# A change to a kernel

A Trainium2 kernel in Tile. Each change is traced through the code before it is run; then its result is given, and at the end why.

## The inputs

From the reference program:

~~~python
D_MODEL = 1024
BATCH = 1
SEQ = 512
DEPTH = 2
CHUNK = 64
HEAD_DIM = 64
QBLOCK = 128
ROPE_THETA = 10000.0
EPS = 1e-6
NEG = -1e30
A_HEADS = 8
IDX_HEADS = 4
IDX_DIM = 64
IDX_TOPK_MAX = 256
B_HEADS = 8
B_PAST_CHUNKS = 8
B_REL_CLIP = 256
C_HEADS = 8
D_HEADS = 8
D_KV_HEADS = 2
D_GROUP = D_HEADS // D_KV_HEADS
D_WINDOW = 128
D_WINDOW_CHUNKS = -(-D_WINDOW // CHUNK)
D_FF = 2816
CONV_WIDTH = 3
N_EVEN = (DEPTH + 1) // 2
N_ODD = DEPTH // 2
EVEN_SPLITS = (A_HEADS * HEAD_DIM, A_HEADS * HEAD_DIM, A_HEADS * HEAD_DIM,
               IDX_HEADS * IDX_DIM, IDX_DIM, IDX_HEADS,
               B_HEADS * HEAD_DIM, B_HEADS * HEAD_DIM, B_HEADS * HEAD_DIM)
ODD_SPLITS = (C_HEADS * HEAD_DIM, C_HEADS * HEAD_DIM, C_HEADS * HEAD_DIM, C_HEADS,
              D_HEADS * HEAD_DIM, D_KV_HEADS * HEAD_DIM, D_KV_HEADS * HEAD_DIM)
EVEN_IN = sum(EVEN_SPLITS)
ODD_IN = sum(ODD_SPLITS)
EVEN_OUT = (A_HEADS + B_HEADS) * HEAD_DIM
_drawn_inputs = setup_inputs
def setup_inputs(seed: int = 0) -> dict:
    key = jax.random.key(seed)
    ks = jax.random.split(key, 17)
    f32 = jnp.float32
    nrm = lambda k, shape, s: jax.random.normal(k, shape, f32) * s
    return {
        'x': nrm(ks[0], (BATCH, SEQ, D_MODEL), 1.0),
        'norm_mix_g': 1.0 + nrm(ks[1], (DEPTH, D_MODEL), 0.1),
        'norm_ffn_g': 1.0 + nrm(ks[2], (DEPTH, D_MODEL), 0.1),
        'norm_out_g': 1.0 + nrm(ks[3], (D_MODEL,), 0.1),
        'even_w_in': nrm(ks[4], (N_EVEN, D_MODEL, EVEN_IN), D_MODEL ** -0.5),
        'even_w_out': nrm(ks[5], (N_EVEN, EVEN_OUT, D_MODEL), EVEN_OUT ** -0.5),
        'idx_k_ln_g': 1.0 + nrm(ks[6], (N_EVEN, IDX_DIM), 0.1),
        'idx_k_ln_b': nrm(ks[7], (N_EVEN, IDX_DIM), 0.02),
        'rel_bias': nrm(ks[8], (N_EVEN, B_HEADS, 2 * B_REL_CLIP + 1), 0.5),
        'odd_w_in': nrm(ks[9], (N_ODD, D_MODEL, ODD_IN), D_MODEL ** -0.5),
        'odd_w_out': nrm(ks[10], (N_ODD, ODD_OUT, D_MODEL), ODD_OUT ** -0.5),
        'forget_b': jax.random.uniform(ks[11], (N_ODD, C_HEADS), f32, 1.0, 5.0),
        'sinks': nrm(ks[12], (N_ODD, D_HEADS), 1.0),
        'ffn_w_up': nrm(ks[13], (DEPTH, D_MODEL, 2 * D_FF), D_MODEL ** -0.5),
        'ffn_conv_w': nrm(ks[14], (DEPTH, CONV_WIDTH, 2 * D_FF), CONV_WIDTH ** -0.5),
        'ffn_conv_b': nrm(ks[15], (DEPTH, 2 * D_FF), 0.02),
        'ffn_w_down': nrm(ks[16], (DEPTH, D_FF, D_MODEL), D_FF ** -0.5),
    }
def setup_inputs(seed=0):
    import zlib
    import numpy as np
    out = dict(_drawn_inputs(seed))
    spreads = {}
    factors = {'idx_k_ln_b': 4.264, 'sinks': 8.0}
    for name, (base, spread) in spreads.items():
        noise = np.random.default_rng([zlib.crc32(name.encode()), seed]).standard_normal(out[name].shape)
        drawn = base * np.exp(spread * noise) if base else spread * noise
        out[name] = jnp.asarray(drawn.astype(out[name].dtype))
    for name, factor in factors.items():
        out[name] = (out[name] * factor).astype(out[name].dtype)
    return out
~~~

## The kernel

This version passes the check below. Parts that the changes do not touch are left out, as marked.

~~~python
from contextlib import ExitStack
import numpy as np
import concourse.bass as bass
import concourse.tile as tile
from concourse import mybir
from concourse.masks import make_identity
from concourse._compat import with_exitstack
F32 = mybir.dt.float32
F32R = mybir.dt.float32r
AF = mybir.ActivationFunctionType
OP = mybir.AluOpType
PSUM = bass.MemoryType.PSUM
D = 1024
SEQ = 512
NT = SEQ // 128
KD = D // 128
HD = 64
# ... lines 18 to 20 left out
BIG = 1e30
# ... lines 22 to 32 left out
    for nm in ("A1", "vA", "A2"):
# ... lines 34 to 53 left out
def ffn_plan(layer):
    plan = []
    for j in range(NFF):
        plan.append(("g", layer, j))
        plan.append(("u", layer, j))
    for g in range(NFF):
        plan.append(("w", layer, g))
    return plan
PLAN = stream_plan()
WIDE = [k for k in PLAN if k[0] not in ("i", "d")]
# ... lines 64 to 74 stand in the diff
    nc = tc.nc
    cp = ctx.enter_context(tc.tile_pool(name="const", bufs=1))
    hp = ctx.enter_context(tc.tile_pool(name="resid", bufs=1))
    xp = ctx.enter_context(tc.tile_pool(name="xt", bufs=1))
    wp = ctx.enter_context(tc.tile_pool(name="wts", bufs=4))
# ... lines 80 to 91 stand in the diff
    ident = cp.tile([128, 128], F32, name="ident")
    make_identity(nc, ident)
    ropeC = cp.tile([128, NT, 2, HD], F32, name="ropeC")
    ropeS = cp.tile([128, NT, 2, HD], F32, name="ropeS")
    ones = cp.tile([128, 128], F32, name="ones")
    R = cp.tile([128, SEQ], F32, name="R")
    lfh = cp.tile([128, 2, NT, 8], F32R, name="lfh")
    class Stream:
        def __init__(self):
            self.pos = 0
            self.ready = {}
# ... lines 103 to 111 left out
            raw = wp.tile([128, 1024], F32, name="raw", tag="raw", bufs=2)
            nc.sync.dma_start(raw[:, :w], src)
            hi = wp.tile([128, 1024], F32R, name="whi", tag="whi")
# ... lines 115 to 129 left out
    class Later:
        def __init__(self):
            self.q = []
# ... lines 133 to 141 left out
        def drain(self):
            while self.q:
                self.q.pop(0)[1]()
    later = Later()
    def mm3(o, lh, ll, rh, rl, start, stop):
        nc.tensor.matmul(o, lh, rh, start=start, stop=False)
        nc.tensor.matmul(o, lh, rl, start=False, stop=False)
        nc.tensor.matmul(o, ll, rh, start=False, stop=stop)
    xT = [xp.tile([128, KD, SEQ], F32R, name=f"xT{i}") for i in range(2)]
# ... lines 151 to 154 left out
        nc.scalar.activation(dh, src, AF.Copy, scale=rs[:, t:t + 1])
# ... lines 156 to 158 left out
    def inv_root(dst, v):
        nc.scalar.activation(dst, v, AF.Sqrt, bias=epsc)
        nc.vector.reciprocal(dst, dst)
    nc.vector.memset(ones, 1.0)
    wt = bank("tp")
    for i in range(9):
        nc.tensor.matmul(wt[:, :128], ones, ones, start=i == 0, stop=i == 8)
    hold_ss = {}
    rs = cp.tile([128, NT], F32, name="rs")
# ... lines 168 to 185 stand in the diff
                eng = nc.vector if p == KD // 2 - 1 else nc.gpsimd
                eng.tensor_tensor(a2, a2, sq, OP.add)
        ss = hold_ss["t"] = sp.tile([128, SEQ], F32, name="scr2", tag="scr2", bufs=2)
# ... lines 189 to 196 stand in the diff
    def token_roots():
        pt = bank("tp", (128, NT))
        for t in range(NT):
            nc.tensor.matmul(pt[:, t:t + 1], hold_ss["t"][:, t * 128:(t + 1) * 128], ones[:, 0:1],
                             start=True, stop=True)
        inv_root(rs, pt)
    def roots(t0=0, t1=NT, copy=True):
        n = t1 - t0
        dg = sp.tile([128, NT, 128], F32, name="os", tag="os", bufs=1)
# ... lines 206 to 217 left out
        def __init__(self):
            self.q = []
        def add(self, gens):
            self.q += list(gens)
            return self
        def step(self, n):
            while n > 0 and self.q:
                try:
                    next(self.q[0])
                    n -= 1
                except StopIteration:
                    self.q.pop(0)
        def run(self):
            while self.q:
                self.step(1)
    def run(gen):
        for _ in gen:
            pass
    def tok_group(name, ncol, evac):
        hold = {}
        def piece(t):
            if t == 0:
                hold["w"] = [W.get((name, g), ncol) for g in range(4)]
            ws = hold["w"]
            o = bank("acc")
            for k in range(KD):
                wh, wl = ws[k // 2]
                mm3(o[:, :ncol], xT[0][:, k, t * 128:(t + 1) * 128], xT[1][:, k, t * 128:(t + 1) * 128],
                    wh[:, k % 2, :], wl[:, k % 2, :], k == 0, k == KD - 1)
                if t == NT - 1:
                    W.ahead(min(2, k // 2))
                yield
            later.tick()
            evac(t, o[:, :ncol])
        return [piece(t) for t in range(NT)]
# ... lines 253 to 262 left out
    def chan_mm(o, ws, c0=0, c1=SEQ):
# ... lines 264 to 269 left out
    def rope(src, t, which, dst, nh):
        tmp = sp.tile([128, 2, 8, HD], F32, name="scr", tag="scr")
# ... lines 272 to 287 left out
                    (v2[:, :, :, 32:64], sv[:, :, :, 0:32], s[:, :, :, 32:64])]
        for d, x, y in trip:
            nc.vector.tensor_tensor(d, x, y, OP.mult)
# ... lines 291 to 297 stand in the diff
            if (c // 2) not in hold:
                hold[c // 2] = W.get((name, c // 2), 128)
            return [x[:, 4 * (c % 2):4 * (c % 2) + 4] for x in hold[c // 2]]
        def mm(c, o, ks, c0=0, c1=SEQ):
# ... lines 302 to 311 left out
        def first():
# ... lines 313 to 322 left out
        def piece(c):
            if c % 2 == 0:
                W.ahead(2)
            o = bank("acc")
            yield from mm(c, o, range(4))
            done(c, o)
        return ([first()] if lead else []) + [piece(c) for c in range(KD) if c not in lead]
# ... lines 330 to 391 stand in the diff
            if e == 1:
# ... lines 393 to 422 stand in the diff
        return f
    def chan_pair(mp, qkey, kkey, store):
        def evac(dh, dl, o, f):
            v = sp.tile([128, SEQ], F32, name="os", tag="os", bufs=1)
            nc.vector.scalar_tensor_tensor(v, o, f, R, op0=OP.mult, op1=OP.mult)
            nc.scalar.activation(dh, v, AF.Copy)
            nc.gpsimd.tensor_tensor(dl, v, dh.bitcast(F32), OP.subtract)
        def q():
            qk = mp.tile([128, 2, 2, SEQ], F32R, name="qk", tag="qk", bufs=3)
# ... lines 432 to 437 left out
        def k():
            qk = store["qk"]
# ... lines 440 to 454 left out
    with ExitStack() as st:
        mp = st.enter_context(tc.tile_pool(name="mix0", bufs=1))
        cmask = mp.tile([128, 128], F32, name="cmask")
# ... lines 458 to 462 left out
        iq = mp.tile([128, 2, 2, SEQ], F32R, name="qk", tag="qk", bufs=3)
        ik = mp.tile([128, 2, 2, SEQ], F32R, name="qk", tag="qk", bufs=3)
# ... lines 465 to 478 left out
            qr = sp.tile([128, 6, HD], F32, name="scr2", tag="scr2", bufs=2)
            rope(raw, t, 1, qr[:, 0:5], 5)
            nc.gpsimd.tensor_copy(qr[:, 5], qr[:, 4])
            def turn():
                pt = bank("tp", (128, 4, 128))
                for b in range(3):
                    nc.tensor.transpose(pt[:, b, :], qr[:, 2 * b:2 * b + 2].rearrange("p a d -> p (a d)"), ident)
                ts_ = slice(t * 128, (t + 1) * 128)
                hilo(iq[:, 0, :, ts_], iq[:, 1, :, ts_], pt[:, 0:2])
                hilo(ik[:, 0, 0, ts_], ik[:, 1, 0, ts_], pt[:, 2])
# ... lines 489 to 498 left out
        work = {}
        def idx_scores(i):
# ... lines 501 to 503 left out
            tmp = mp.tile([128, 2, 512], F32, name="P", tag="P", bufs=2)
            for hp in range(2):
# ... lines 506 to 511 left out
                for e in range(2):
                    hh = 2 * hp + e
                    rl = tmp[:, e, :w]
                    nc.scalar.activation(rl, ss_[e], AF.Relu)
                    if hh == 0:
                        nc.vector.tensor_scalar(wk, rl, wi[:, i, 0:1], 0.0, op0=OP.mult, op1=OP.add)
# ... lines 518 to 524 stand in the diff
            vb += 1
            if vb >= 2 and vb < 5:
                if vb == 2:
                    later.drain()
                idx_scores(vb - 1)
        def topk(i):
            wk = work[i]
            for r in range(TOPK // 8):
                m8 = smp.tile([128, 8], F32, name="m8", tag="m8")
                nc.vector.max(m8, wk)
                nc.vector.match_replace(wk, m8, wk, -3e38)
            nc.vector.tensor_scalar(wk, wk, -2e38, BIG, op0=OP.is_gt, op1=OP.mult)
            nc.gpsimd.memset(wk[0:64, 128 * i + 64:128 * i + 128], BIG)
        def bias_b(hh):
            def f():
                T = mp.tile([128, 512], F32, name="T", tag="T", bufs=2)
                nc.sync.dma_start(T, a["relb"][hh])
                nc.gpsimd.tensor_scalar(T, T, -1.0, 1.0, op0=OP.mult, op1=OP.mult)
                nc.gpsimd.memset(T[0:64, 448:512], BIG)
                return [T[:, 384 - 128 * i:512] for i in range(NT)]
            return f
        pairs = [{} for _ in range(8)]
        VA = {}
        qkA = {}
# ... lines 549 to 552 left out
        def evac_A(half):
            def f(t, o):
                if t == 0:
                    for p in range(2):
                        qkA[2 * half + p] = mp.tile([128, 2, 2, SEQ], F32R, name="qk", tag="qk", bufs=3)
                qr = sp.tile([128, 8, HD], F32, name="scr2", tag="scr2", bufs=2)
                rope(o.rearrange("p (a d) -> p a d", a=8), t, slice(0, 2), qr, 8)
                def turn():
                    pt = bank("tp", (128, 2, 2, 128))
                    for b in range(4):
                        nc.tensor.transpose(pt[:, b // 2, b % 2, :],
                                            qr[:, 2 * b:2 * b + 2].rearrange("p a d -> p (a d)"), ident)
                    for p in range(2):
                        qk = qkA[2 * half + p]
                        ts_ = slice(t * 128, (t + 1) * 128)
                        hilo(qk[:, 0, :, ts_], qk[:, 1, :, ts_], pt[:, :, p, :])
                later.push(1, turn)
            return f
        for f in chan_pair(mp, ("qB", 0), ("kB", 0), pairs[0]):
            run(f)
        fill = Fill()
# ... lines 574 to 620 stand in the diff
            fp = st.enter_context(tc.tile_pool(name=f"ffn{layer}", bufs=1))
            cw = fp.tile([128, 192], F32, name="cw")[:, :4 * NC_FF].rearrange("p (a b) -> p a b", b=4)
            nc.sync.dma_start(cw, a["conv"][layer])
            act = [fp.tile([128, 2, SEQ], F32R, name=f"act{j}") for j in range(NFF)]
            def conv(o, c, dst):
                v = fp.tile([128, SEQ], F32, name="ov", tag="ov", bufs=2)
                nc.vector.tensor_tensor(v, o, R, OP.mult)
# ... lines 628 to 639 left out
                tmp = sp.tile([128, 2, SEQ], F32, name="scr", tag="scr")
# ... lines 641 to 674 left out
    def lead_sums(cols):
        pt = sums["t"] = bank("tp", (128, NT))
        for t in range(cols.start // 128, cols.stop // 128):
            nc.tensor.matmul(pt[:, t:t + 1], hold_ss["t"][:, t * 128:(t + 1) * 128], ones[:, 0:1],
                             start=t * 128 == cols.start, stop=False)
# ... lines 680 to 700 stand in the diff
    load_rope()
    with ExitStack() as st:
        mp = st.enter_context(tc.tile_pool(name="mix1", bufs=1))
        fb = cp.tile([128, 8], F32, name="fb")
        nc.sync.dma_start(fb, a["forget_b"].partition_broadcast(128))
        nsink = cp.tile([128, 8], F32, name="nsink")
        sink = cp.tile([128, 8], F32, name="sink")
# ... lines 708 to 712 left out
        nc.gpsimd.affine_select(out=trif, in_=trif, pattern=[[1, SEQ]], compare_op=OP.is_ge, fill=0.0,
                                base=0, channel_multiplier=-1)
        nc.vector.tensor_copy(tri, trif)
        kdT = mp.tile([128, 2, SEQ], F32R, name="kdT")
        VD = mp.tile([128, NT, 2, 2, HD], F32R, name="VD")
# ... lines 718 to 721 left out
            qr = sp.tile([128, 2, HD], F32, name="scr2", tag="scr2", bufs=2)
            rope(o[:, 0:128].rearrange("p (a d) -> p a d", a=2), t, 1, qr, 2)
            def turn():
                pt = bank("tp", (128, 128))
                nc.tensor.transpose(pt, qr.rearrange("p a d -> p (a d)"), ident)
                hilo(kdT[:, 0, t * 128:(t + 1) * 128], kdT[:, 1, t * 128:(t + 1) * 128], pt)
# ... lines 728 to 739 left out
        nc.scalar.activation(e1, e1, AF.Ln, bias=1.0)
# ... lines 741 to 744 left out
        VC = mp.tile([128, NT, 8, 2, HD], F32R, name="VS", tag="VS", bufs=1)
        vC = tok_group("vC", 512, evac_v(VC, 8))
        run(vC[0])
        run(vC[1])
        pf = bank("acc")[:8, :]
        for j in range(NT):
            for b in range(2):
# ... lines 752 to 758 stand in the diff
        nc.vector.tensor_tensor(FTh[32:40], FT, FTh[0:8].bitcast(F32), OP.subtract)
        run(vC[2])
        nF = cp.tile([128, NT, 8], F32, name="nF")
        pt = bank("tp", (128, NT, 8))
        for t in range(NT):
            nc.tensor.transpose(pt[:, t, :], FT[:, t * 128:(t + 1) * 128], ident[:8, :8])
        nc.vector.tensor_scalar(nF, pt, -1.0, None, op0=OP.mult)
        run(vC[3])
# ... lines 767 to 776 stand in the diff
                for i in range(NT):
                    w = 128 * (i + 1)
                    G = Gt[:, 64 * i * (i + 1):64 * (i + 1) * (i + 2)]
                    nc.scalar.activation(G, pb[:, :w], AF.Identity, bias=nF[:, i, hh:hh + 1])
                    dg = G[:, i * 128:w]
                    nc.gpsimd.affine_select(out=dg, in_=dg, pattern=[[-1, 128]], compare_op=OP.is_ge,
                                            fill=BIG, base=0, channel_multiplier=1)
                    gs.append(G)
                return gs
            return f
        for f in chan_pair(mp, ("qC", 0), ("kC", 0), pairs[0]):
            run(f)
        fill = Fill()
        for p in range(1, 4):
            fill.add(chan_pair(mp, ("qC", p), ("kC", p), pairs[p]))
        qd = {}
        def evac_qd(t, o):
            if t == 0:
                for g in range(2):
                    qd[g] = mp.tile([128, 2, 2, SEQ], F32R, name="qk", tag="qk", bufs=3)
            qr = sp.tile([128, 8, HD], F32, name="scr2", tag="scr2", bufs=2)
            rope(o.rearrange("p (a d) -> p a d", a=8), t, 0, qr, 8)
            def turn():
                pt = bank("tp", (128, 4, 128))
                for b in range(4):
                    nc.tensor.transpose(pt[:, b, :], qr[:, 2 * b:2 * b + 2].rearrange("p a d -> p (a d)"), ident)
                ts_ = slice(t * 128, (t + 1) * 128)
                for g in range(2):
                    hilo(qd[g][:, 0, :, ts_], qd[g][:, 1, :, ts_], pt[:, 2 * g:2 * g + 2, :])
# ... lines 806 to 890 stand in the diff
                r = slice(64 * g, 64 * g + 64)
                nc.scalar.activation(Yd[r], o[64 * (1 - g):64 * (1 - g) + 64], AF.Copy)
                nc.vector.tensor_tensor(Yd[r], o[r], Yd[r], OP.add)
# ... lines 894 to 927 stand in the diff
    f = {k: np.ascontiguousarray(v) for k, v in inp.items()}
    w0, w1 = f["even_w_in"][0], f["odd_w_in"][0]
# ... lines 930 to 932 left out
    qc, kc, vc, fc, qd, kd, vd = [int(v) for v in np.cumsum([0, 512, 512, 512, 8, 512, 128])]
# ... lines 934 to 938 left out
    def blocks(w, ck):
        return np.concatenate([w[k * 128:(k + 1) * 128, c * 128:(c + 1) * 128] for c, k in ck], axis=1)
    def proj(w, g):
        return blocks(w, [(c, k) for c in (2 * g, 2 * g + 1) for k in range(4)])
# ... lines 943 to 947 left out
        nm = key[0]
# ... lines 949 to 956 left out
        if nm in ("A1", "A2"):
# ... lines 958 to 1003 left out
    for nm, tab in (("ropeC", C), ("ropeS", S)):
        both = np.stack([tab * sc, tab], axis=1)
# ... lines 1006 to 1021 left out
~~~

## The check

Each version is built for the chip and then run in the instruction-level simulator with its race detector on. The run must end, and the outputs must be finite and agree with the reference within bounds. A version can fail by a data race, a semaphore race, a deadlock, NaN or inf, wrong values, a read of memory that it has not written, or a refusal by the build. The simulator fills memory that was never written with NaN and refuses most reads of bytes that still belong to an earlier tile. Tile gives a tile its slot at its first write; tiles of one tag take their slots in the order in which the code first writes them, while other ready work may be reordered; a deadlock over slots is found when the kernel is built.

## Change 1, to the kernel above

~~~diff
--- before.py
+++ after.py
@@ -64,11 +64,11 @@
 WIDE_AT = {k: i for i, k in enumerate(WIDE)}
 NI = 324
 ND = 264
-FILL_B = (9, 11, 9, 8, 8, 19, 8, 7)
-FILL_A = (22, 17, 10, 10, 11, 6, 5, 3)
-FILL_C = (6, 15, 11, 8, 8, 9, 7, 15)
-FILL_D = ((1, 1, 1, 1), (1, 1, 1, 1), (1, 1, 2, 0), (1, 1, 1, 1),
-          (1, 1, 1, 1), (1, 1, 1, 1), (0, 2, 2, 2), (1, 2, 2, 0))
+FILL_B = (8, 20, 21, 22, 22)
+FILL_A = (23, 30, 16, 14, 11)
+FILL_C = (6, 18, 16, 15, 12)
+FILL_D = (10, 9, 9, 9, 8)
+PARTS = (0, 20, 40, 50, 60, 72, 90, 100)
 X_TO_W = {1: 2, 3: 3, 5: 4}
 @with_exitstack
 def trunk(ctx, tc, a, out):
@@ -80,12 +80,12 @@
     sp = ctx.enter_context(tc.tile_pool(name="scr", bufs=2))
     smp = ctx.enter_context(tc.tile_pool(name="small", bufs=8))
     psum = ctx.enter_context(tc.tile_pool(name="psum", bufs=2, space=PSUM))
-    banks = {"acc": 3, "s": 3, "tp": 2}
+    banks = {"acc": 2, "s": 4, "tp": 2}
     def bank(tag, shape=(128, 512)):
         return psum.tile(list(shape), F32, name=tag, tag=tag, bufs=banks[tag])
-    h = hp.tile([128, KD, SEQ], F32, name="h")
+    H = {"h": hp.tile([128, KD, SEQ], F32, name="h", tag="h")}
     def load_x(c):
-        nc.sync.dma_start(h[:, c, :], a["x"][:, c, :])
+        nc.sync.dma_start(H["h"][:, c, :], a["x"][:, c, :])
     load_x(0)
     gT = cp.tile([128, 64], F32, name="gT")[:, :5 * KD].rearrange("p (a b) -> p a b", a=5)
     nc.sync.dma_start(gT, a["gains"])
@@ -168,18 +168,18 @@
     def squares(c):
         if c == 0:
             hold_ss["t"] = sp.tile([128, SEQ], F32, name="scr2", tag="scr2", bufs=2)
-            nc.scalar.activation(hold_ss["t"], h[:, 0, :], AF.Square, scale=1.0 / 32.0)
+            nc.scalar.activation(hold_ss["t"], H["h"][:, 0, :], AF.Square, scale=1.0 / 32.0)
             return
         ss = hold_ss["t"]
         sq = sp.tile([128, SEQ], F32, name="os", tag="os", bufs=1)
-        nc.scalar.activation(sq, h[:, c, :], AF.Square, scale=1.0 / 32.0)
+        nc.scalar.activation(sq, H["h"][:, c, :], AF.Square, scale=1.0 / 32.0)
         eng = nc.vector if c == KD - 1 else nc.gpsimd
         eng.tensor_tensor(ss, ss, sq, OP.add)
     def squares_ahead():
         a2 = None
         for p in range(KD // 2):
             sq = sp.tile([128, 2, SEQ], F32, name="scr", tag="scr")
-            nc.scalar.activation(sq, h[:, 2 * p:2 * p + 2, :], AF.Square, scale=1.0 / 32.0)
+            nc.scalar.activation(sq, H["h"][:, 2 * p:2 * p + 2, :], AF.Square, scale=1.0 / 32.0)
             if a2 is None:
                 a2 = sq
             else:
@@ -189,8 +189,8 @@
         nc.vector.tensor_tensor(ss, a2[:, 0], a2[:, 1], OP.add)
     def absorb(c, n, sq=True):
         g = gT[:, n, c:c + 1]
-        nc.scalar.activation(xT[0][:, c, :], h[:, c, :], AF.Copy, scale=g)
-        nc.vector.scalar_tensor_tensor(xT[1][:, c, :], h[:, c, :], g, xT[0][:, c, :].bitcast(F32),
+        nc.scalar.activation(xT[0][:, c, :], H["h"][:, c, :], AF.Copy, scale=g)
+        nc.vector.scalar_tensor_tensor(xT[1][:, c, :], H["h"][:, c, :], g, xT[0][:, c, :].bitcast(F32),
                                        op0=OP.mult, op1=OP.subtract)
         if sq:
             squares(c)
@@ -291,7 +291,7 @@
         for d in (dst if isinstance(dst, list) else [dst]):
             nc.gpsimd.tensor_tensor(d, t1, t2, OP.add)
     def add_resid(c, o, cols=slice(0, SEQ)):
-        nc.vector.tensor_tensor(h[:, c, cols], o[:, cols], h[:, c, cols], OP.add)
+        nc.vector.tensor_tensor(H["h"][:, c, cols], o[:, cols], H["h"][:, c, cols], OP.add)
     def out_half(name, ys, after=None, lead=(), cut=SEQ):
         hold = {}
         def weights(c):
@@ -330,62 +330,82 @@
     def load_rope():
         nc.sync.dma_start(ropeC, a["ropeC"])
         nc.sync.dma_start(ropeS, a["ropeS"])
-    class Head:
+    class Pair:
         def __init__(self, mp, job, ybufs):
             self.mp, self.job, self.ybufs = mp, job, ybufs
-            self.where = {}
-        def begin(self):
-            self.nm = smp.tile([128, NT], F32, name="nm", tag="s4")
-            self.sm = smp.tile([128, NT], F32, name="sm", tag="s4")
-            P = self.mp.tile([128, 1280], F32, name="P", tag="P", bufs=2)
-            self.L = [P[:, 64 * i * (i + 1):64 * (i + 1) * (i + 2)] for i in range(NT)]
+            self.where = [{}, {}]
+            self.L, self.nm, self.sm = [None] * 2, [None] * 2, [None] * 2
+            self.o = [None] * 2
         def score(self):
-            qk, r0 = self.job["qk"], self.job["r0"]
-            both = bank("s")
-            self.s = [both[:, 0:128], both[:, 128:384], bank("s")[:, :384], bank("s")]
-            for i, s in enumerate(self.s):
+            qk = self.job["qk"]
+            one = [bank("tp") for _ in range(2)]
+            two = [bank("s") for _ in range(2)]
+            three = [bank("s") for _ in range(2)]
+            self.s = [[two[e][:, 0:128], one[e][:, :256], two[e][:, 128:512], three[e]]
+                      for e in range(2)]
+            todo = []
+            for e, order in ((0, (1, 2, 0, 3)), (1, (2, 0, 3, 1))):
+                at = 0
+                for i in order:
+                    for n, (b, c) in enumerate(((0, 0), (0, 1), (1, 0))):
+                        todo.append((at, e, i, n, b, c))
+                        at += i + 1
+            last = None
+            for _, e, i, n, b, c in sorted(todo):
                 w = 128 * (i + 1)
-                q0, q1 = [qk[r0:r0 + 64, b, 0, i * 128:w] for b in range(2)]
-                k0, k1 = [qk[r0:r0 + 64, b, 1, 0:w] for b in range(2)]
-                mm3(s, q0, q1, k0, k1, True, True)
-        def soft(self, i):
-            s = self.s[i]
-            L, nm, sm = self.L[i], self.nm[:, i:i + 1], self.sm[:, i:i + 1]
-            nc.vector.tensor_tensor_reduce(out=L, in0=s, in1=self.job["bias"][i], scale=1.0, scalar=3e38,
-                                           op0=OP.add, op1=OP.min, accum_out=nm)
-            nc.scalar.activation(L, L, AF.Exp, scale=-1.0, bias=nm, accum_out=sm)
-            nc.vector.reciprocal(sm, sm)
-            nc.gpsimd.tensor_scalar(L, L, sm, 1.0, op0=OP.mult, op1=OP.mult)
-        def turn(self, pk):
+                r = slice(64 * e, 64 * e + 64)
+                ins = nc.tensor.matmul(self.s[e][i], qk[r, b, 0, i * 128:w], qk[r, c, 1, 0:w],
+                                       start=n == 0, stop=n == 2)
+                if last is not None:
+                    tc.keep_in_program_order(ins)
+                last = ins
+        def begin(self, e):
+            self.nm[e] = smp.tile([128, NT], F32, name="nm", tag="s4")
+            self.sm[e] = smp.tile([128, NT], F32, name="sm", tag="s4")
+            P1 = self.mp.tile([128, 256], F32, name="P1", tag="P1", bufs=4)
+            self.L[e] = [None, P1, None, None]
+        def rest(self, e):
+            P = self.mp.tile([128, 1024], F32, name="P", tag="P", bufs=2)
+            self.L[e][0], self.L[e][2], self.L[e][3] = P[:, 0:128], P[:, 128:512], P[:, 512:1024]
+        def soft(self, e, rows):
+            for i in rows:
+                L, nm, sm = self.L[e][i], self.nm[e][:, i:i + 1], self.sm[e][:, i:i + 1]
+                nc.vector.tensor_tensor_reduce(out=L, in0=self.s[e][i], in1=self.job["bias"][e][i], scale=1.0,
+                                               scalar=3e38, op0=OP.add, op1=OP.min, accum_out=nm)
+                nc.scalar.activation(L, L, AF.Exp, scale=-1.0, bias=nm, accum_out=sm)
+                nc.vector.reciprocal(sm, sm)
+                nc.gpsimd.tensor_scalar(L, L, sm, 1.0, op0=OP.mult, op1=OP.mult)
+        def turn(self, e, n):
+            pk = ([0], [1, 3], [2])[n]
             pt = bank("tp")
             off = 0
             at = {}
             for j in pk:
                 at[j] = off
                 for i in range(j, NT):
-                    nc.tensor.transpose(pt[:, off:off + 128], self.L[i][:, j * 128:(j + 1) * 128], ident)
+                    nc.tensor.transpose(pt[:, off:off + 128], self.L[e][i][:, j * 128:(j + 1) * 128], ident)
                     off += 128
-            th = self.mp.tile([128, 512], F32R, name="PTh", tag="PTh", bufs=3)
-            tl = self.mp.tile([128, 512], F32R, name="PTl", tag="PTl", bufs=3)
+            w, tag, bufs = (256, "PS", 1) if n == 2 else (512, "PT", 2)
+            th = self.mp.tile([128, w], F32R, name=tag + "h", tag=tag + "h", bufs=bufs)
+            tl = self.mp.tile([128, w], F32R, name=tag + "l", tag=tag + "l", bufs=bufs)
             hilo(th[:, :off], tl[:, :off], pt[:, :off])
             for j in pk:
-                self.where[j] = (th, tl, at[j])
-        def av(self, js, first, last):
-            if first:
-                self.o = bank("acc")
-            for j in js:
-                th, tl, off = self.where[j]
-                n = 512 - 128 * j
-                v = self.job["V"][:, j].rearrange("p a d -> p (a d)")
-                st, sp_ = first and j == js[0], last and j == js[-1]
-                nc.tensor.matmul(self.o[:, j * 128:512], v, th[:, off:off + n], start=st, stop=False)
-                nc.tensor.matmul(self.o[:, j * 128:512], v, tl[:, off:off + n], start=False, stop=sp_)
-        def store(self):
-            job, o = self.job, self.o
-            e = job["e"]
+                self.where[e][j] = (th, tl, at[j])
+        def av(self, e, n):
+            if n == 0:
+                self.o[e] = bank("tp")
+            o = self.o[e]
+            for j in ([0, 1, 3], [2])[n]:
+                th, tl, off = self.where[e][j]
+                w = 512 - 128 * j
+                v = self.job["V"](e)[:, j].rearrange("p a d -> p (a d)")
+                nc.tensor.matmul(o[:, j * 128:512], v, th[:, off:off + w], start=j == 0, stop=False)
+                nc.tensor.matmul(o[:, j * 128:512], v, tl[:, off:off + w], start=False, stop=j == 2)
+        def store(self, e):
+            job, o = self.job, self.o[e]
             if e == 0:
-                job["pair"]["Y"] = self.mp.tile([128, 512], F32, name="Y", tag="Y", bufs=self.ybufs)
-            Y = job["pair"]["Y"]
+                job["Y"] = self.mp.tile([128, 512], F32, name="Y", tag="Y", bufs=self.ybufs)
+            Y = job["Y"]
             r = slice(64 * e, 64 * e + 64)
             nc.scalar.activation(Y[r], o[64 * (1 - e):64 * (1 - e) + 64], AF.Copy)
             nc.vector.tensor_tensor(Y[r], o[r], Y[r], OP.add)
@@ -393,30 +413,53 @@
                 y = job["pair"]["y"] = self.mp.tile([128, 2, 512], F32R, name="yT", tag="yT",
                                                     bufs=5 if self.ybufs == 2 else 4)
                 hilo(y[:, 0], y[:, 1], Y)
-    def weave(prev, cur, fill, n):
-        parts = [n * (i + 1) // 3 - n * i // 3 for i in range(3)]
+    def weave(prev, cur, fill, n, mid=None):
+        cut = [n * p // 100 for p in PARTS]
+        parts = [b - a for a, b in zip(cut, cut[1:])]
+        if prev is not None:
+            prev.turn(0, 0)
         if cur is not None:
-            cur.begin()
             cur.score()
-            cur.soft(0)
+            for e in range(2):
+                cur.begin(e)
+                cur.soft(e, (1,))
         if prev is not None:
-            prev.turn([0])
-        if cur is not None:
-            cur.soft(1)
-        if prev is not None:
-            prev.turn([1, 3])
-        if cur is not None:
-            cur.soft(2)
-            cur.soft(3)
+            prev.turn(0, 1)
         fill.step(parts[0])
         if prev is not None:
-            prev.turn([2])
-            prev.av([0, 1, 3], True, False)
+            prev.turn(0, 2)
+        if cur is not None:
+            cur.rest(0)
+            cur.soft(0, (2, 0, 3))
+        if prev is not None:
+            prev.av(0, 0)
         fill.step(parts[1])
         if prev is not None:
-            prev.av([2], False, True)
-            prev.store()
+            prev.av(0, 1)
+            prev.store(0)
+        if mid is not None:
+            mid(0)
         fill.step(parts[2])
+        if prev is not None:
+            prev.turn(1, 0)
+        fill.step(parts[3])
+        if prev is not None:
+            prev.turn(1, 1)
+        fill.step(parts[4])
+        if prev is not None:
+            prev.turn(1, 2)
+        if cur is not None:
+            cur.rest(1)
+            cur.soft(1, (2, 0, 3))
+        if prev is not None:
+            prev.av(1, 0)
+        if mid is not None:
+            mid(1)
+        fill.step(parts[5])
+        if prev is not None:
+            prev.av(1, 1)
+            prev.store(1)
+        fill.step(parts[6])
     def evac_v(VS, nh):
         def f(t, o):
             hilo_s(VS[:, t, :, 0, :], VS[:, t, :, 1, :], o.rearrange("p (h d) -> p h d", h=nh), t)
@@ -518,7 +561,7 @@
                     else:
                         nc.vector.scalar_tensor_tensor(wk, rl, wi[:, i, hh:hh + 1], wk, op0=OP.mult, op1=OP.add)
             nc.gpsimd.memset(wk[0:64, w - 64:w], -BIG)
-        VB = mp.tile([128, NT, 8, 2, HD], F32R, name="VS", tag="VS", bufs=1)
+        VB = hp.tile([128, NT, 8, 2, HD], F32R, name="VB", tag="h")
         vb = 0
         for f in tok_group("vB", 512, evac_v(VB, 8)):
             run(f)
@@ -574,47 +617,40 @@
         for p in range(1, 4):
             fill.add(chan_pair(mp, ("qB", p), ("kB", p), pairs[p]))
         fill.add(tok_group("A1", 512, evac_A(0)))
-        items = [("B", hh, FILL_B[hh]) for hh in range(8)] + \
-                [("A", hh, FILL_A[hh]) for hh in range(8)]
+        fill.add(tok_group("vA", 512, evac_vA))
+        fill.add(tok_group("A2", 512, evac_A(1)))
+        fill.add(out_half("oB", lambda k: pairs[k]["y"]))
         pend = None
-        nb = {0: bias_b(0)()}
-        fill.step(4)
-        for kind, hh, steps in items:
-            p = hh // 2
-            if kind == "B":
-                job = dict(qk=pairs[p]["qk"], r0=64 * (hh % 2), e=hh % 2, pair=pairs[p],
-                           V=VB[:, :, hh], bias=nb.pop(hh))
-                if hh < 7:
-                    nb[hh + 1] = bias_b(hh + 1)()
-            else:
-                if hh == 0:
-                    fill.run()
-                    for i in (1, 2, 3):
-                        topk(i)
-                    fill.add(tok_group("vA", 512, evac_vA))
-                    fill.add(tok_group("A2", 512, evac_A(1)))
-                    fill.step(9)
-                    later.drain()
-                    steps -= 9
-                if hh == 4:
-                    fill.run()
-                    fill.add(out_half("oB", lambda k: pairs[k]["y"]))
-                    fill.step(5)
-                    later.drain()
-                    steps -= 5
-                job = dict(qk=qkA[p], r0=64 * (hh % 2), e=hh % 2, pair=pairs[4 + p],
-                           bias=[cmask, work[1], work[2], work[3]])
-            head = Head(mp, job, 2)
-            if kind == "A" and hh == 1:
-                fill.step(8)
-                pend.job["V"] = VA["t"][:, :, 0]
-                steps -= 8
-            weave(pend, head, fill, steps)
-            if kind == "A" and hh >= 1:
-                job["V"] = VA["t"][:, :, hh]
-            pend = head
+        nb = {hh: bias_b(hh)() for hh in range(2)}
+        fill.step(FILL_B[0])
+        def next_b(p):
+            def f(e):
+                if p < 3:
+                    nb[2 * p + 2 + e] = bias_b(2 * p + 2 + e)()
+            return f
+        for p in range(4):
+            job = dict(qk=pairs[p]["qk"], pair=pairs[p], V=lambda e, p=p: VB[:, :, 2 * p + e],
+                       bias=[nb.pop(2 * p + e) for e in range(2)])
+            cur = Pair(mp, job, 2)
+            weave(pend, cur, fill, FILL_B[p + 1], next_b(p))
+            pend = cur
+        for i in (1, 2, 3):
+            topk(i)
+        later.drain()
+        for p in range(4):
+            if p == 2:
+                later.drain()
+            job = dict(qk=qkA[p], pair=pairs[4 + p], V=lambda e, p=p: VA["t"][:, :, 2 * p + e],
+                       bias=[[cmask, work[1], work[2], work[3]]] * 2)
+            cur = Pair(mp, job, 2)
+            weave(pend, cur, fill, FILL_A[p])
+            if p == 0:
+                H["h"] = hp.tile([128, KD, SEQ], F32, name="h", tag="h")
+                for c in range(KD):
+                    load_x(c)
+            pend = cur
         fill.add(out_half("oA", lambda k: pairs[4 + k]["y"], after=lambda c: absorb(c, 1), lead=(0, 1, 2)))
-        weave(pend, None, fill, 11)
+        weave(pend, None, fill, FILL_A[4])
         fill.run()
     def ffn(layer, after):
         with ExitStack() as st:
@@ -680,21 +716,21 @@
     def finish(c, cols):
         if c < KD - 1:
             squares(c)
-            nc.scalar.activation(h[:, c, :], h[:, c, :], AF.Copy, scale=gT[:, 4, c:c + 1])
+            nc.scalar.activation(H["h"][:, c, :], H["h"][:, c, :], AF.Copy, scale=gT[:, 4, c:c + 1])
             return
         w = cols.stop - cols.start
         t0, t1 = cols.start // 128, cols.stop // 128
         pt = sums["t"]
         sq = sp.tile([128, SEQ], F32, name="os", tag="os", bufs=1)
-        nc.scalar.activation(sq[:, cols], h[:, c, cols], AF.Square, scale=1.0 / 32.0)
+        nc.scalar.activation(sq[:, cols], H["h"][:, c, cols], AF.Square, scale=1.0 / 32.0)
         for t in range(t0, t1):
             nc.tensor.matmul(pt[:, t:t + 1], sq[:, t * 128:(t + 1) * 128], ones[:, 0:1], start=False,
                              stop=t == t1 - 1)
-        nc.scalar.activation(h[:, c, cols], h[:, c, cols], AF.Copy, scale=gT[:, 4, c:c + 1])
+        nc.scalar.activation(H["h"][:, c, cols], H["h"][:, c, cols], AF.Copy, scale=gT[:, 4, c:c + 1])
         inv_root(rs[:, t0:t1], pt[:, t0:t1])
         r = roots(t0, t1, False)[:, :w]
         for c0, c1 in ((0, 1), (1, 3), (3, 5), (5, 8)):
-            v = h[:, c0:c1, cols]
+            v = H["h"][:, c0:c1, cols]
             nc.vector.tensor_tensor(v, v, r[:, None, :].to_broadcast([128, c1 - c0, w]), OP.mult)
             nc.sync.dma_start(out[:, cols.start // 256, c0:c1, :], v)
     ffn(0, lambda c, cols: absorb(c, 2))
@@ -752,7 +788,7 @@
                 nc.tensor.matmul(pf[:, j * 128:], lfh[:, b, j, :], tri[:, :512 - 128 * j],
                                  start=(j == 0 and b == 0), stop=(j == NT - 1 and b == 1))
         FT = mp.tile([8, SEQ], F32, name="FT", tag="Y")
-        FTh = mp.tile([40, SEQ], F32R, name="FTh")
+        FTh = mp.tile([128, SEQ], F32R, name="FTh")
         nc.vector.memset(FTh.bitcast(F32), 0.0)
         nc.vector.tensor_copy(FT, pf)
         nc.vector.tensor_copy(FTh[0:8], FT)
@@ -767,10 +803,10 @@
         pairs = [{} for _ in range(4)]
         def bias_c(hh):
             def f():
-                sel = mp.tile([40, 128], F32R, name="sel", tag="sel", bufs=1)
-                nc.vector.tensor_tensor(sel, ident[:40, hh:hh + 1].to_broadcast([40, 128]),
-                                        ident[:40, 32 + hh:33 + hh].to_broadcast([40, 128]), OP.add)
-                pb = bank("tp")
+                sel = mp.tile([128, 128], F32R, name="sel", tag="sel", bufs=1)
+                nc.vector.tensor_tensor(sel, ident[:, hh:hh + 1].to_broadcast([128, 128]),
+                                        ident[:, 32 + hh:33 + hh].to_broadcast([128, 128]), OP.add)
+                pb = bank("s")
                 nc.tensor.matmul(pb, sel, FTh, start=True, stop=True)
                 gs = []
                 Gt = mp.tile([128, 1280], F32, name="G", tag="G")
@@ -806,85 +842,101 @@
             later.push(1, turn)
         fill.add(tok_group("qD", 512, evac_qd))
         pend = None
-        nb = {0: bias_c(0)()}
-        fill.step(2)
-        for hh in range(8):
-            p = hh // 2
-            job = dict(qk=pairs[p]["qk"], r0=64 * (hh % 2), e=hh % 2, pair=pairs[p],
-                       V=VC[:, :, hh], bias=nb.pop(hh))
-            head = Head(mp, job, 1)
-            weave(pend, head, fill, FILL_C[hh])
-            if hh < 7:
-                nb[hh + 1] = bias_c(hh + 1)()
-            pend = head
-        fill.run()
+        nb = {hh: bias_c(hh)() for hh in range(2)}
+        fill.step(FILL_C[0])
+        def next_c(p):
+            def f(e):
+                if p < 3:
+                    nb[2 * p + 2 + e] = bias_c(2 * p + 2 + e)()
+            return f
+        for p in range(4):
+            job = dict(qk=pairs[p]["qk"], pair=pairs[p], V=lambda e, p=p: VC[:, :, 2 * p + e],
+                       bias=[nb.pop(2 * p + e) for e in range(2)])
+            cur = Pair(mp, job, 1)
+            weave(pend, cur, fill, FILL_C[p + 1], next_c(p))
+            pend = cur
         Yds = {}
         dmask = mp.tile([128, 256], F32, name="dmask", tag="G")
         nc.gpsimd.memset(dmask, 0.0)
         nc.gpsimd.memset(dmask[0:64, 192:256], BIG)
         nc.gpsimd.memset(dmask[64:128, 0:64], BIG)
         class Unit:
-            def __init__(self, i, g):
-                self.i, self.g = i, g
+            def __init__(self, i):
+                self.i = i
                 self.nk = 256 if i else 128
                 self.blocks = [i - 1, i] if i else [0]
-            def begin(self):
-                self.nm = smp.tile([128, 4], F32, name="nm", tag="s4")
-                self.sm = smp.tile([128, 4], F32, name="sm", tag="s4")
-                self.es = smp.tile([128, 4], F32, name="es", tag="s4")
-                self.P = mp.tile([128, 4, 256], F32, name="P", tag="P", bufs=2)
-                self.pts = []
-            def score(self, u):
-                i, g, nk = self.i, self.g, self.nk
+                self.nm, self.sm, self.es, self.P = [None] * 2, [None] * 2, [None] * 2, [None] * 2
+                self.pts, self.o = [[], []], [None] * 2
+            def score(self):
+                i, nk = self.i, self.nk
                 k0 = (i + 1) * 128 - nk
-                r = slice(64 * g, 64 * g + 64)
-                s = bank("s", (128, 2, 256))
-                qt = qd[u]
-                for e in range(2):
-                    mm3(s[:, e, :nk], qt[r, 0, e, i * 128:(i + 1) * 128], qt[r, 1, e, i * 128:(i + 1) * 128],
-                        kdT[r, 0, k0:k0 + nk], kdT[r, 1, k0:k0 + nk], True, True)
-                for e in range(2):
-                    j = 2 * u + e
-                    L = self.P[:, j, :nk]
-                    nc.vector.tensor_tensor_reduce(out=L, in0=s[:, e, :nk], in1=dmask[:, 256 - nk:256],
-                                                   scale=1.0, scalar=nsink[:, 4 * g + j:4 * g + j + 1],
-                                                   op0=OP.add, op1=OP.min, accum_out=self.nm[:, j:j + 1])
-                    nc.scalar.activation(L, L, AF.Exp, scale=-1.0, bias=self.nm[:, j:j + 1],
-                                         accum_out=self.sm[:, j:j + 1])
-                c = slice(2 * u, 2 * u + 2)
-                es, sm = self.es[:, c], self.sm[:, c]
-                nc.vector.tensor_tensor(es, self.nm[:, c], sink[:, 4 * g + 2 * u:4 * g + 2 * u + 2], OP.add)
-                nc.scalar.activation(es, es, AF.Exp)
-                nc.vector.tensor_tensor(sm, sm, es, OP.add)
-                nc.vector.reciprocal(sm, sm)
-                for e in range(2):
-                    j = 2 * u + e
-                    L = self.P[:, j, :nk]
-                    if j == 3:
-                        nc.scalar.activation(L, L, AF.Copy, scale=self.sm[:, j:j + 1])
-                    else:
-                        nc.gpsimd.tensor_scalar(L, L, self.sm[:, j:j + 1], 1.0, op0=OP.mult, op1=OP.mult)
-            def turn(self, n):
+                qs = slice(i * 128, (i + 1) * 128)
+                self.s = [[bank("s", (128, 2, 256)) for _ in range(2)] for _ in range(2)]
+                last = None
+                for u in range(2):
+                    for e in range(2):
+                        for n, (b, c) in enumerate(((0, 0), (0, 1), (1, 0))):
+                            for g in range(2):
+                                r = slice(64 * g, 64 * g + 64)
+                                ins = nc.tensor.matmul(self.s[u][g][:, e, :nk], qd[u][r, b, e, qs],
+                                                       kdT[r, c, k0:k0 + nk], start=n == 0, stop=n == 2)
+                                if last is not None:
+                                    tc.keep_in_program_order(ins)
+                                last = ins
+            def begin(self, g):
+                self.nm[g] = smp.tile([128, 4], F32, name="nm", tag="s4")
+                self.sm[g] = smp.tile([128, 4], F32, name="sm", tag="s4")
+                self.es[g] = smp.tile([128, 4], F32, name="es", tag="s4")
+            def rest(self, g):
+                self.P[g] = mp.tile([128, 4, 256], F32, name="P", tag="P", bufs=2)
+            def soft(self, g, rows):
+                nk = self.nk
+                if rows == (1,):
+                    return
+                for u in range(2):
+                    for e in range(2):
+                        j = 2 * u + e
+                        L = self.P[g][:, j, :nk]
+                        nc.vector.tensor_tensor_reduce(out=L, in0=self.s[u][g][:, e, :nk],
+                                                       in1=dmask[:, 256 - nk:256], scale=1.0,
+                                                       scalar=nsink[:, 4 * g + j:4 * g + j + 1],
+                                                       op0=OP.add, op1=OP.min, accum_out=self.nm[g][:, j:j + 1])
+                        nc.scalar.activation(L, L, AF.Exp, scale=-1.0, bias=self.nm[g][:, j:j + 1],
+                                             accum_out=self.sm[g][:, j:j + 1])
+                    c = slice(2 * u, 2 * u + 2)
+                    es, sm = self.es[g][:, c], self.sm[g][:, c]
+                    nc.vector.tensor_tensor(es, self.nm[g][:, c], sink[:, 4 * g + 2 * u:4 * g + 2 * u + 2], OP.add)
+                    nc.scalar.activation(es, es, AF.Exp)
+                    nc.vector.tensor_tensor(sm, sm, es, OP.add)
+                    nc.vector.reciprocal(sm, sm)
+                    for e in range(2):
+                        j = 2 * u + e
+                        L = self.P[g][:, j, :nk]
+                        if j == 3:
+                            nc.scalar.activation(L, L, AF.Copy, scale=self.sm[g][:, j:j + 1])
+                        else:
+                            nc.gpsimd.tensor_scalar(L, L, self.sm[g][:, j:j + 1], 1.0, op0=OP.mult, op1=OP.mult)
+            def turn(self, g, n):
                 if n >= len(self.blocks):
                     return
                 pt = bank("tp", (128, 4, 128))
                 for j in range(4):
-                    nc.tensor.transpose(pt[:, j, :], self.P[:, j, n * 128:(n + 1) * 128], ident)
-                th = mp.tile([128, 4, 128], F32R, name="PTh", tag="PTh", bufs=3)
-                tl = mp.tile([128, 4, 128], F32R, name="PTl", tag="PTl", bufs=3)
+                    nc.tensor.transpose(pt[:, j, :], self.P[g][:, j, n * 128:(n + 1) * 128], ident)
+                th = mp.tile([128, 4, 128], F32R, name="PTh", tag="PTh", bufs=2)
+                tl = mp.tile([128, 4, 128], F32R, name="PTl", tag="PTl", bufs=2)
                 hilo(th, tl, pt)
-                self.pts.append((th, tl))
-            def av(self, n):
+                self.pts[g].append((th, tl))
+            def av(self, g, n):
                 if n >= len(self.blocks):
                     return
                 if n == 0:
-                    self.o = bank("acc", (128, 4, 128))
-                th, tl = self.pts[n]
-                v = VD[:, self.blocks[n], self.g].rearrange("p a d -> p (a d)")
-                nc.tensor.matmul(self.o, v, th, start=n == 0, stop=False)
-                nc.tensor.matmul(self.o, v, tl, start=False, stop=n == len(self.blocks) - 1)
-            def store(self):
-                i, g, o = self.i, self.g, self.o
+                    self.o[g] = bank("tp", (128, 4, 128))
+                th, tl = self.pts[g][n]
+                v = VD[:, self.blocks[n], g].rearrange("p a d -> p (a d)")
+                nc.tensor.matmul(self.o[g], v, th, start=n == 0, stop=False)
+                nc.tensor.matmul(self.o[g], v, tl, start=False, stop=n == len(self.blocks) - 1)
+            def store(self, g):
+                i, o = self.i, self.o[g]
                 if g == 0:
                     Yds[i] = mp.tile([128, 4, 128], F32, name="Y", tag="Y")
                 Yd = Yds[i]
@@ -894,34 +946,16 @@
                 if g == 1:
                     c = slice(i * 128, (i + 1) * 128)
                     hilo(ydt[:, :, 0, c], ydt[:, :, 1, c], Yd)
-        last, pend = pend, Unit(0, 0)
-        pend.begin()
-        pend.score(0)
-        last.turn([0])
-        pend.score(1)
-        last.turn([1, 3])
-        later.drain()
-        last.turn([2])
-        last.av([0, 1, 3, 2], True, True)
-        last.store()
-        ydt = mp.tile([128, 4, 2, SEQ], F32R, name="VS", tag="VS", bufs=1)
-        fill.add(out_half("oC", lambda k: pairs[k]["y"]))
-        fill.add(out_half("oD", lambda k: ydt[:, k], after=lambda c: absorb(c, 3), lead=(0, 1, 2), cut=256))
-        units = [Unit(i, g) for i in range(NT) for g in range(2)][1:]
-        for n, u in enumerate(units + [None]):
-            parts = FILL_D[n]
-            if u is not None:
-                u.begin()
-                u.score(0)
-                u.score(1)
-            pend.turn(0)
-            pend.turn(1)
-            fill.step(parts[0] + parts[1])
-            pend.av(0)
-            pend.av(1)
-            pend.store()
-            fill.step(parts[2] + parts[3])
-            pend = u
+        for i in range(NT + 1):
+            if i == 1:
+                ydt = mp.tile([128, 4, 2, SEQ], F32R, name="VS", tag="VS", bufs=1)
+                fill.add(out_half("oC", lambda k: pairs[k]["y"]))
+                fill.add(out_half("oD", lambda k: ydt[:, k], after=lambda c: absorb(c, 3), lead=(0, 1, 2), cut=256))
+            if i == 3:
+                later.drain()
+            cur = Unit(i) if i < NT else None
+            weave(pend, cur, fill, FILL_D[i])
+            pend = cur
         fill.run()
     ffn(1, finish)
 def _layout(inp):
~~~

### Trace

1. The diff, hunk by hunk.
 - Constants: `FILL_*` become per-pair counts; `PARTS` is new.
 - `banks`: acc 2, s 4, tp 2.
 - `h` becomes `H["h"]` in `hp`, tag "h"; `squares`, `absorb`, `add_resid`, `finish` follow the name.
 - `Head` becomes `Pair`: two heads at once, tags P1 (4), P (2), PT (2), PS (1), scores in s and tp banks.
 - `weave` gets seven fill parts and a `mid` callback.
 - `VB` moves to tag "h".
 - The even-layer loop runs over pairs; `H["h"]` is reallocated and x is reloaded.
 - `FTh` and `sel` grow to 128 partitions; `pb` moves from tp to s.
 - The odd-layer loop runs over pairs, with two `bias_c` ahead; `Unit` takes both groups; `ydt` is created at i == 1.

2. PSUM total: 2 + 4 + 2 = 8 banks, which the Trainium skill's PSUM page gives as the whole memory. It fits.

3. `h` and `VB`. Old h is 8·512·4 = 16384 bytes and VB is 4·8·2·64·4 = 16384, one slot of tag "h". Does `oB` add into the wrong h? A `tok_group` piece yields 8 times. The yields of `chan_pair` are left out; the old sums (83 and 83 for the two layers' queues) fit 8 per half, so 48 for three pairs. Then A1, vA, A2 end at 144. The new h is made after 93 + 23 = 116 steps, after `prev.av` of the last B pair has been written. `oB` looks `H["h"]` up lazily after 144, so it finds the reloaded tile.

4. Readiness of operands, on the same counts. B pair 1 is scored at 28 (ready at 16), pair 2 at 49 (32), pair 3 at 71 (48). A1 ends at 80 before A scoring at 93. `VA["t"]` ends near 113, before 116. A2's last evac falls on step 145, and `FILL_A` reaches 146 before p == 2, where `later.drain()` runs the last turn. Narrow, yet in order.

5. `Pair.score` groups. For e = 0 the starts are row 1 at 0, 2, 4; row 2 at 6, 9, 12; row 0 at 15, 16, 17; row 3 at 18, 22, 26. For e = 1: row 2 at 0, 3, 6; row 0 at 9, 10, 11; row 3 at 12, 16, 20; row 1 at 24, 26, 28. Rows 0 and 2 share `two[e]`, and row 2's group ends before row 0's `start`, so the bank-wide bit clear described on the skill's PSUM page hits only a finished group. The two row tiles never share a bank: e = 0 owns one[0], two[0], three[0]. The order is held by `tc.keep_in_program_order(ins)`, whose body is not printed; its name is taken at its word.
   First writes per tag: tp one[0], then one[1] (at 24); s two[1], two[0], three[1] (12), three[0] (18).

6. Slots in the even layer. T has `bufs=2`: T0 and T1 are live, T2 is asked for in `mid(0)` after `soft(0, (2, 0, 3))`, T3 in `mid(1)` after `soft(1, ...)`. P1 has four slots for prev's two and cur's two. P has two; `rest(0)` follows `prev.turn(0, 2)`. While the pairs are scored, no s bank is held by anything besides scores. This layer drains.

7. Odd layer, biases. `mp` there is `tile_pool(name="mix1", bufs=1)`, and `Gt = mp.tile([128, 1280], F32, name="G", tag="G")` names no bufs, so G has one slot. The old loop wrote `nb[hh + 1]` only after head hh had consumed its bias. The new one needs two: `nb = {hh: bias_c(hh)() for hh in range(2)}`. G1's first write waits until G0's last read, `soft(0, ...)` row 3. Meanwhile `pb` of bias 1, now `bank("s")`, is filled but its readers are the four activations into G1, so it keeps an s bank. Question: can four s banks still serve the scores?

8. Pair 0, with prev None. Held: pb1. two[1], two[0], three[1] take the other three; three[0] waits. two[1] and three[1] need G1 to be read. two[0] is read by `soft(0)` rows 2 and 0, which need G0 (present) and P[0] (a fresh slot). They run, two[0] frees, three[0] gets its bank, row 3 is read, G0 frees, G1 is written. Pair 0 gets through.
   In `mid(0)`, G2 waits on G1's readers, `soft(1, ...)` of pair 0, which need nothing from G2; pb2 is then released. In `mid(1)`, `bias_c(3)` fills pb3, and G3 waits for G2's last reader: `soft(0)` row 3 of pair 1.

9. Pair 1, with prev = pair 0. s banks: pb3 held until G3; two[1], two[0], three[1] take the rest; three[0] waits for one of them.
   - pb3 needs G3, which needs G2 free, which needs row 3 of e = 0, which is three[0].
   - two[1] and three[1] are freed by `soft(1, (2, 0, 3))`, which reads G3.
   - two[0] is freed by `soft(0)` rows 2 and 0, writing the new P[0] from `rest(0)`.
   P has two slots, prev's P[0] and P[1]. P[0] is released only after `prev.turn(0, 2)`, whose pk [2] reads L[2] and L[3]; P[1] later still.
   `prev.turn(0, 1)` and `prev.turn(0, 2)` open with `pt = bank("tp")`, coded after `cur.score()`. Tiles of a tag are first written in code order, so both follow one[1]. One[1]'s first matmul is at 24, after three[0]'s at 18, in the kept order.
   The ring: three[0] → two[0] released → new P[0] → prev.turn(0, 2) → one[1] written → three[0]. Every other bank leads back to three[0] through G3.

10. Can reordering escape? Only `prev.turn(0, 0)` precedes one[0]; it releases no P, since turns 1 and 2 still read it. Fill pieces use acc, and any tp turn of theirs comes after one[1] too. A different choice of free s slot does not add a fifth bank: pb3, two[1], two[0], three[1], three[0] are five tiles for four slots. No path remains.

11. Remaining places. `sel` and `FTh` at 128 partitions: `nc.vector.memset(FTh.bitcast(F32), 0.0)` covers all rows, and rows past 40 contribute zero. Unit 0 reads qd columns 0:128, turned near step 65 of 67 (the tick body is left out); units 1 and 2 are scored at 77 and 86 against 73 and 81; unit 3 follows `later.drain()`. `ydt` takes VC's slot after the last `av`. In `Unit.score` each bank is written from one row tile with groups in sequence. An SBUF total cannot be formed.

12. Weighing: arithmetic and ordering elsewhere close. The cycle in step 9 comes from one G slot, pb on s, and two biases held at once; it is present on every schedule that keeps tag order, and it would be met at build before any value is computed. The forecast is a deadlock over slots in the odd layer at pair 1.

Verdict before the run: it deadlocks (chance of passing: 9 in 100).

### Result

The version deadlocked.

~~~text
DeadlockException: Deadlock detected!
Tile sel_6464 (needed by I-6465, InstTensorTensor from kernel.py::807) is waiting for a slot of tag 'sel' (without tag= or offset=, a tile's tag is its name) of pool 'mix1' (bufs=1); all of that tag's slots are held by sel_6371.
Tile G_6213 (needed by I-6214, InstActivation from kernel.py::816) is waiting for a slot of tag 'G' (without tag= or offset=, a tile's tag is its name) of pool 'mix1' (bufs=1); all of that tag's slots are held by G_6152.
Tile s_6261 (needed by I-6280, InstMatmult from kernel.py::357) is waiting for a slot of tag 's' (without tag= or offset=, a tile's tag is its name) of pool 'psum' (bufs=4); all of that tag's slots are held by s_6211, s_6259, s_6260, s_6262.
Tile P_6337 (needed by I-6338, InstCustomDveAnt from kernel.py::373) is waiting for a slot of tag 'P' (without tag= or offset=, a tile's tag is its name) of pool 'mix1' (bufs=2); all of that tag's slots are held by P_6123, P_6196.
Tile scr2_7110 (needed by I-7115, InstTensorTensor from kernel.py::292) is waiting for a slot of tag 'scr2' (without tag= or offset=, a tile's tag is its name) of pool 'scr' (bufs=2); all of that tag's slots are held by scr2_6841, scr2_6958.
Tile raw_7894 (needed by I-7895, InstDMACopy from kernel.py::113) is waiting for a slot of tag 'raw' (without tag= or offset=, a tile's tag is its name) of pool 'wts' (bufs=2); all of that tag's slots are held by raw_7708, raw_7804.
Tile whi_7710 (needed by I-7712, InstActivation from kernel.py::116) is waiting for a slot of tag 'whi' (without tag= or offset=, a tile's tag is its name) of pool 'wts' (bufs=4); all of that tag's slots are held by whi_7172, whi_7191, whi_7442, whi_7605.
If the tiles on a line above must be live at the same time, raise bufs= for their tag or give some of them another tag.
  line 1051, in kernel: with tile.TileContext(nc) as tc:
~~~

## Trying a fix

Step 9 found this ring. `G_6213` waits behind `G_6152`; its `pb`, `s_6211`, with `s_6259`, `s_6260` and `s_6262` fills tag `s`, so `s_6261` waits. `P_6337` waits behind `P_6123` and `P_6196`. The second bias must come after head 0's last read.

~~~diff
--- before.py
+++ after.py
@@ -414,5 +414,5 @@
                                                     bufs=5 if self.ybufs == 2 else 4)
                 hilo(y[:, 0], y[:, 1], Y)
-    def weave(prev, cur, fill, n, mid=None):
+    def weave(prev, cur, fill, n, mid=None, late=None):
         cut = [n * p // 100 for p in PARTS]
         parts = [b - a for a, b in zip(cut, cut[1:])]
@@ -421,5 +421,5 @@
         if cur is not None:
             cur.score()
-            for e in range(2):
+            for e in range(2 if late is None else 1):
                 cur.begin(e)
                 cur.soft(e, (1,))
@@ -432,4 +432,8 @@
             cur.rest(0)
             cur.soft(0, (2, 0, 3))
+            if late is not None:
+                cur.job["bias"][1] = late()
+                cur.begin(1)
+                cur.soft(1, (1,))
         if prev is not None:
             prev.av(0, 0)
@@ -843,16 +847,16 @@
         fill.add(tok_group("qD", 512, evac_qd))
         pend = None
-        nb = {hh: bias_c(hh)() for hh in range(2)}
+        nb = {0: bias_c(0)()}
         fill.step(FILL_C[0])
         def next_c(p):
             def f(e):
-                if p < 3:
-                    nb[2 * p + 2 + e] = bias_c(2 * p + 2 + e)()
+                if p < 3 and e == 1:
+                    nb[2 * p + 2] = bias_c(2 * p + 2)()
             return f
         for p in range(4):
             job = dict(qk=pairs[p]["qk"], pair=pairs[p], V=lambda e, p=p: VC[:, :, 2 * p + e],
-                       bias=[nb.pop(2 * p + e) for e in range(2)])
+                       bias=[nb.pop(2 * p), None])
             cur = Pair(mp, job, 1)
-            weave(pend, cur, fill, FILL_C[p + 1], next_c(p))
+            weave(pend, cur, fill, FILL_C[p + 1], next_c(p), bias_c(2 * p + 1))
             pend = cur
         Yds = {}
~~~

Each bias now starts after the last read of the previous `G`, so no `pb` holds an `s` bank during scoring and all four score tiles fit. `one[1]` keeps one `tp` bank longer, while the previous pair's turns pass through the other. SBUF does not grow, unlike with a second 5120-byte `G`. What remains is a fault hidden behind this one, in the `Unit` part or in left-out lines; passing is more likely than not. Chance of passing: 77 in 100.

The patched version passed the check.

The run confirms that the patched version builds and passes; it was not run on a chip. The patch cures the fault for the check, since the second bias is asked for only after the first head's reads, so its `pb` is first written after the pair's score tiles. The try's words that no `pb` holds an `s` bank during scoring go too far. A `pb` can still hold one while it waits for G, but the reads which that G waits for use score tiles first written before that `pb`, so the wait closes no ring. It gives up preparing two biases ahead and, in the odd layer's four pairs, the early row 1 of the second head. The even layer keeps both, as T has two slots. No hunk was tested alone.

## Why change 1 failed

The rule comes from the message: a tile waits until a slot of its tag is free, and that slot is freed only after the last use of the tile that holds it. A wait for G therefore also holds the PSUM bank whose contents are to be copied into G.

Before the change, `nb[hh + 1] = bias_c(hh + 1)()` stood after `weave` of head hh, so each G was asked for after its predecessor's readers, and `pb` was a tp tile that took no score bank.

On a chip nothing is reached: the build stops while the instructions are being ordered.

On a chip. The build stops while the instructions are being ordered, so no program exists and nothing reaches a chip.

The trace in hindsight. Step 9 decided it, with the single G slot from step 7; step 10's count of five tiles for four slots held.

One number is false. Step 3 says "83 and 83 for the two layers' queues"; the old odd-layer sum is 79 + 2 = 81, while the even one is 79 + 4 = 83. The conclusion of 8 steps per half still fits.

Steps 9 and 10 rest on the unprinted body of `tc.keep_in_program_order(ins)`, and step 10's fill pieces on the partly left-out `chan_pair`; no tp wait is printed, so the link through `one[1]` stays likely. The listed `sel`, `scr2`, `raw` and `whi` waits are likely downstream. The trace named no second fault, and the patched version met none in the check.

To carry over. When a loop over single items becomes a loop over pairs, count the live tiles of every tag against its slots, including tags whose `bufs` is only the pool's default, and follow which PSUM tile is held by a reader that waits for such a slot.
